# Rescheduling of the output-projection tail and feed-forward stage: earlier operand loads, operand-sum jobs on a finer step grid, and a later modulation transpose

A Trainium2 kernel in Tile, reviewed for correctness before it was run.

## The reference

~~~python
import jax, jax.numpy as jnp
from jax import lax
import numpy as np
D_MODEL = 1024
BATCH = 1
SEQ = 2048
DEPTH = 1
D_MIX = D_MODEL
D_MLSTM = D_MIX // 2
D_POOL = D_MIX - D_MLSTM
N_MLSTM_HEADS = 4
HEAD_DIM = D_MLSTM // N_MLSTM_HEADS
POOL_WINDOWS = (2, 4, 8, 16)
N_POOL_GROUPS = len(POOL_WINDOWS)
POOL_GROUP_DIM = D_POOL // N_POOL_GROUPS
N_DIRS = 2
N_GATE_COLS = N_DIRS * 2 * N_MLSTM_HEADS
D_IN_PROJ = 4 * D_MLSTM + N_GATE_COLS + D_POOL
D_FF = 4 * D_MODEL
CHUNK = 128
EPS = 1e-6
kernel_name = "hybrid_mlstm_pool_adaln_encoder"
def _rmsnorm(x, g):
    xf = x.astype(jnp.float32)
    y = xf * lax.rsqrt(jnp.mean(xf * xf, axis=-1, keepdims=True) + EPS)
    return (y * g.astype(jnp.float32)).astype(x.dtype)
def _modulate(h, shift, scale):
    return h * (1 + scale[:, None, :]) + shift[:, None, :]
def _mlstm_scan(q, k, v, log_i, log_f):
    B, H, S, Dh = q.shape
    nc = S // CHUNK
    def to_chunks(a):
        a = a.reshape((B, H, nc, CHUNK) + a.shape[3:])
        return jnp.moveaxis(a, 2, 0)
    xs = (to_chunks(q), to_chunks(k), to_chunks(v), to_chunks(log_f), to_chunks(log_i))
    tril = jnp.tril(jnp.ones((CHUNK, CHUNK), dtype=bool))
    def step(carry, inp):
        C, n, m = carry
        q_c, k_c, v_c, lf, li = inp
        b = jnp.cumsum(lf, axis=-1)
        d = b[..., :, None] - b[..., None, :] + li[..., None, :]
        d = jnp.where(tril, d, -jnp.inf)
        inter = b + m[..., None]
        m_t = jnp.maximum(inter, jnp.max(d, axis=-1))
        w = jnp.exp(d - m_t[..., None])
        a = jnp.exp(inter - m_t)
        s = jnp.einsum('bhtd,bhsd->bhts', q_c, k_c) * w
        num = (jnp.einsum('bhts,bhse->bhte', s, v_c)
               + a[..., None] * jnp.einsum('bhtd,bhde->bhte', q_c, C))
        den = jnp.sum(s, axis=-1) + a * jnp.einsum('bhtd,bhd->bht', q_c, n)
        h = num / jnp.maximum(jnp.abs(den), jnp.exp(-m_t))[..., None]
        b_last = b[..., -1]
        g = b_last[..., None] - b + li
        m_new = jnp.maximum(b_last + m, jnp.max(g, axis=-1))
        decay = jnp.exp(b_last + m - m_new)
        wk = jnp.exp(g - m_new[..., None])
        C_new = decay[..., None, None] * C + jnp.einsum('bhs,bhsd,bhse->bhde', wk, k_c, v_c)
        n_new = decay[..., None] * n + jnp.einsum('bhs,bhsd->bhd', wk, k_c)
        return (C_new, n_new, m_new), h
    init = (jnp.zeros((B, H, Dh, Dh), jnp.float32),
            jnp.zeros((B, H, Dh), jnp.float32),
            jnp.zeros((B, H), jnp.float32))
    _, hs = lax.scan(step, init, xs)
    return jnp.moveaxis(hs, 0, 2).reshape(B, H, S, Dh)
def _multiscale_pool(u, w_pool, pool_scale):
    B, S, _ = u.shape
    uf = u.astype(jnp.float32).reshape(B, S, N_POOL_GROUPS, POOL_GROUP_DIM)
    prefix = jnp.concatenate([jnp.zeros_like(uf[:, :1]), jnp.cumsum(uf, axis=1)], axis=1)
    t = jnp.arange(S)
    means = []
    for gi, win in enumerate(POOL_WINDOWS):
        lo = jnp.clip(t - win // 2, 0, S)
        hi = jnp.clip(t + win // 2, 0, S)
        p = prefix[:, :, gi]
        cnt = (hi - lo).astype(jnp.float32)
        means.append((p[:, hi] - p[:, lo]) / cnt[None, :, None])
    pooled = jnp.stack(means, axis=2)
    mixed = (pooled - uf).astype(u.dtype)
    y = jnp.einsum('bsgc,gce->bsge', mixed, w_pool).reshape(B, S, D_POOL)
    return y * pool_scale
def _mixer(h, w_in, b_igate, b_fgate, g_head, w_pool, pool_scale, w_out):
    B, S, _ = h.shape
    H = N_MLSTM_HEADS
    proj = jnp.einsum('bsd,dp->bsp', h, w_in)
    cuts = [D_MLSTM, 2 * D_MLSTM, 3 * D_MLSTM, 4 * D_MLSTM, 4 * D_MLSTM + N_GATE_COLS]
    q, k, v, o, gates, u = jnp.split(proj, cuts, axis=-1)
    def heads(a):
        return a.reshape(B, S, H, HEAD_DIM).transpose(0, 2, 1, 3).astype(jnp.float32)
    qh = heads(q) * (HEAD_DIM ** -0.5)
    kh = heads(k)
    vh = heads(v)
    gates = gates.astype(jnp.float32).reshape(B, S, N_DIRS, 2, H).transpose(2, 3, 0, 4, 1)
    log_i = gates[:, 0] + b_igate.astype(jnp.float32)[:, None, :, None]
    log_f = jax.nn.log_sigmoid(gates[:, 1] + b_fgate.astype(jnp.float32)[:, None, :, None])
    def flip(a):
        return jnp.flip(a, axis=2)
    h_fwd = _mlstm_scan(qh, kh, vh, log_i[0], log_f[0])
    h_bwd = flip(_mlstm_scan(flip(qh), flip(kh), flip(vh), flip(log_i[1]), flip(log_f[1])))
    hm = h_fwd + h_bwd
    hm = hm * lax.rsqrt(jnp.mean(hm * hm, axis=-1, keepdims=True) + EPS)
    hm = hm * g_head.astype(jnp.float32).reshape(H, 1, HEAD_DIM)
    hm = hm.transpose(0, 2, 1, 3).reshape(B, S, D_MLSTM)
    y_a = (jax.nn.sigmoid(o.astype(jnp.float32)) * hm).astype(h.dtype)
    y_b = _multiscale_pool(u, w_pool, pool_scale)
    y = jnp.concatenate([y_a, y_b], axis=-1)
    return jnp.einsum('bsm,md->bsd', y, w_out)
def setup_inputs(seed: int = 0) -> dict:
    key = jax.random.key(seed)
    ks = jax.random.split(key, 17)
    f32 = jnp.float32
    H = N_MLSTM_HEADS
    def nrm(k, shape, scale):
        return jax.random.normal(k, shape, f32) * scale
    x = nrm(ks[0], (BATCH, SEQ, D_MODEL), 1.0)
    c = nrm(ks[1], (BATCH, D_MODEL), 1.0)
    w_ada = nrm(ks[2], (DEPTH, D_MODEL, 6 * D_MODEL), D_MODEL ** -0.5)
    b_ada = nrm(ks[3], (DEPTH, 6 * D_MODEL), 0.02)
    g_mix = 1.0 + nrm(ks[4], (DEPTH, D_MODEL), 0.05)
    w_in = nrm(ks[5], (DEPTH, D_MODEL, D_IN_PROJ), D_MODEL ** -0.5)
    b_igate = nrm(ks[6], (DEPTH, N_DIRS, H), 0.1)
    b_fgate = (jnp.broadcast_to(jnp.linspace(3.0, 6.0, H, dtype=f32), (DEPTH, N_DIRS, H))
               + nrm(ks[7], (DEPTH, N_DIRS, H), 0.1))
    g_head = 1.0 + nrm(ks[8], (DEPTH, D_MLSTM), 0.05)
    w_pool = nrm(ks[9], (DEPTH, N_POOL_GROUPS, POOL_GROUP_DIM, POOL_GROUP_DIM), POOL_GROUP_DIM ** -0.5)
    pool_scale = 1.0 + nrm(ks[10], (DEPTH, D_POOL), 0.1)
    w_out = nrm(ks[11], (DEPTH, D_MIX, D_MODEL), D_MIX ** -0.5)
    g_ffn = 1.0 + nrm(ks[12], (DEPTH, D_MODEL), 0.05)
    w_ff1 = nrm(ks[13], (DEPTH, D_MODEL, D_FF), D_MODEL ** -0.5)
    w_ff2 = nrm(ks[14], (DEPTH, D_FF, D_MODEL), D_FF ** -0.5)
    g_final = 1.0 + nrm(ks[15], (D_MODEL,), 0.05)
    return {"x": x, "c": c, "w_ada": w_ada, "b_ada": b_ada, "g_mix": g_mix, "w_in": w_in,
            "b_igate": b_igate, "b_fgate": b_fgate, "g_head": g_head, "w_pool": w_pool,
            "pool_scale": pool_scale, "w_out": w_out, "g_ffn": g_ffn, "w_ff1": w_ff1,
            "w_ff2": w_ff2, "g_final": g_final}
def reference(x, c, w_ada, b_ada, g_mix, w_in, b_igate, b_fgate, g_head, w_pool,
              pool_scale, w_out, g_ffn, w_ff1, w_ff2, g_final):
    c_act = jax.nn.silu(c)
    for l in range(DEPTH):
        mod = c_act @ w_ada[l] + b_ada[l]
        sh1, sc1, gt1, sh2, sc2, gt2 = jnp.split(mod, 6, axis=-1)
        h = _modulate(_rmsnorm(x, g_mix[l]), sh1, sc1)
        x = x + gt1[:, None, :] * _mixer(h, w_in[l], b_igate[l], b_fgate[l], g_head[l],
                                         w_pool[l], pool_scale[l], w_out[l])
        h = _modulate(_rmsnorm(x, g_ffn[l]), sh2, sc2)
        a = jnp.square(jax.nn.relu(jnp.einsum('bsd,df->bsf', h, w_ff1[l])))
        x = x + gt2[:, None, :] * jnp.einsum('bsf,fd->bsd', a, w_ff2[l])
    return _rmsnorm(x, g_final)
_drawn_inputs = setup_inputs
def setup_inputs(seed=0):
    import zlib
    import numpy as np
    out = dict(_drawn_inputs(seed))
    spreads = {}
    factors = {'b_igate': 8.0, 'g_head': 5.602}
    for name, (base, spread) in spreads.items():
        noise = np.random.default_rng([zlib.crc32(name.encode()), seed]).standard_normal(out[name].shape)
        drawn = base * np.exp(spread * noise) if base else spread * noise
        out[name] = __import__('jax').numpy.asarray(drawn.astype(out[name].dtype))
    for name, factor in factors.items():
        out[name] = (out[name] * factor).astype(out[name].dtype)
    return out
~~~

## The kernel before

This version passed the check below.

Parts that the change does not touch are left out, as marked.

~~~python
from contextlib import ExitStack
import concourse.bass as bass
import concourse.tile as tile
from concourse import mybir
from concourse.masks import make_identity
from concourse._compat import with_exitstack
F32 = mybir.dt.float32
F32R = mybir.dt.float32r
BF16 = mybir.dt.bfloat16
AF = mybir.ActivationFunctionType
ALU = mybir.AluOpType
PSUM = bass.MemoryType.PSUM
DRAM = bass.MemoryType.DRAM
P = 128
D = 1024
T = 2048
KT = D // P
NT = T // P
NB = T // 512
H = 4
DFF = 4096
NF = DFF // P
EPS = 1e-6
WIN = (2, 4, 8, 16)
NEG = -1.0e30
EVERY = 2
MODS = (range(16, 20), range(20, 28), range(28, 38), range(38, 48))
VG = 272
@with_exitstack
def block_kernel(ctx, tc, x, x_t, cb, w_ada, b_ada, g_mix, g_ffn, g_head, p_scale, w_col, w_vg,
# ... lines 31 to 35 left out
    dram = ctx.enter_context(tc.tile_pool(name="dram", bufs=1, space=DRAM))
    const = ctx.enter_context(tc.tile_pool(name="const", bufs=1))
    big = ctx.enter_context(tc.tile_pool(name="big", bufs=7))
    mix = ExitStack()
    big8 = mix.enter_context(tc.tile_pool(name="big8", bufs=1))
    wq = mix.enter_context(tc.tile_pool(name="wq", bufs=2))
    wp = mix.enter_context(tc.tile_pool(name="wp", bufs=2))
    psA = mix.enter_context(tc.tile_pool(name="psA", bufs=2, space=PSUM))
    def raw(name, n=D):
        t = wp.tile([P, D], F32, tag="raw", name=name, bufs=3)
        return t[:, :n]
    def evt(name):
        return wp.tile([P, 528], F32, tag="ev", name=name, bufs=3)
    def mm(name):
        return psA.tile([P, 512], F32, tag="mm", name=name)
    def tp(name):
        return psA.tile([P, 512], F32, tag="tp", name=name)
    ident = const.tile([P, P], F32, name="ident")
    make_identity(nc, ident)
    ones = const.tile([P, P], F32, name="ones")
    gp.memset(ones, 1.0)
    mhalf = const.tile([P, 4], F32, name="mhalf")
    gp.memset(mhalf, -0.5)
    def small(name, src, n):
        t = const.tile([P, n], F32, name=name)
        dma(t, src)
        return t
    c_bc = wp.tile([P, D], F32, tag="bc", name="c_bc", bufs=1)
# ... lines 64 to 67 left out
    mod = const.tile([P, 48], F32, name="mod")
    s1 = const.tile([P, KT], F32, name="s1")
    s2 = const.tile([P, KT], F32, name="s2")
    G2 = const.tile([P, 2, P], F32, name="G2")
    rstd2 = const.tile([P, NT], F32, name="rstd2")
# ... lines 73 to 75 left out
    qk_d = [[dram.tile([P, 2, 512], F32, name=f"qkd{h}_{b}") for b in range(NB)] for h in range(H)]
    kw_d = [[dram.tile([P, 4, P], F32, name=f"kwd{h}_{b}") for b in range(NB)] for h in range(H)]
    v_d = [dram.tile([H, P, 4, 129], F32, name=f"vd{b}") for b in range(NB)]
    o_d = [dram.tile([P, H, 512], F32, name=f"od{b}") for b in range(NB)]
    hm_d = [dram.tile([P, H, 512], F32, name=f"hmd{b}") for b in range(NB)]
    yb_d = [dram.tile([P, 4, 512], F32, name=f"ybd{b}") for b in range(NB)]
    ua_d = dram.tile([H * NT, 2, 2, P], F32, name="uad")
    mod_d = dram.tile([48, P], F32, name="modd")
    wo_d = [dram.tile([P, D], F32, name=f"wod{g}") for g in range(4)]
    xa_d = [[dram.tile([P, 2, D], F32, name=f"xad{c}_{q}") for q in range(8)] for c in range(4)]
    h2_d = [dram.tile([P, KT, 512], F32, name=f"h2d{b}") for b in range(NB)]
    th_d = [dram.tile([4, P, 4, 512], F32, name=f"thd{s}") for s in range(2)]
    tw_d = [dram.tile([7, P, 4, 512], F32, name=f"twd{c}") for c in range(4)]
    a_d = [[dram.tile([4, P, 7, 4, P], F32, name=f"ad{c}_{s}") for s in range(2)] for c in range(4)]
    def mod_col(j, w=None):
# ... lines 91 to 94 left out
        ve.tensor_tensor(mod[:, j:j + 1], mod[:, j:j + 1], bada[:, j:j + 1], ALU.add)
    def rstd_of(dst, ss, n):
        m = dst.shape[1]
        gp.tensor_scalar(dst, ss, 1.0 / n, EPS, ALU.mult, ALU.add)
        gp.tensor_tensor(dst, dst, mhalf[:, :m], ALU.pow)
    Hh, Hl = [None] * NB, [None] * NB
    with tc.tile_pool(name="pv", bufs=1) as pv, tc.tile_pool(name="psV", bufs=2, space=PSUM) as psV:
        sgc = pv.tile([P, D], F32, tag="xt", name="sgc", bufs=4)
# ... lines 103 to 114 left out
        def h_tiles(b):
            Hh[b] = big.tile([P, KT, 512], F32R, tag="big", name=f"Hh{b}")
            Hl[b] = (big8 if b == NB - 1 else big).tile([P, KT, 512], F32R, tag="big", name=f"Hl{b}")
        def first_block():
            ts = []
            for i in range(4):
                t = pv.tile([P, D], F32, tag="xt", name=f"xt{i}", bufs=4)
# ... lines 122 to 127 left out
        def later_block(b):
# ... lines 129 to 136 left out
            for q in range(4):
                t = pv.tile([P, 2, 512], F32, tag="xt", name=f"xk{b}_{q}", bufs=4)
# ... lines 139 to 146 left out
        def split_k(b, k, src):
            hf = pv.tile([P, 512], F32, tag="hf", name=f"hf{b}_{k}", bufs=2)
# ... lines 149 to 160 left out
        def vg_weights():
            for p2 in range(KT // 2):
                r = raw(f"vg{p2}", 2 * VG).rearrange("p (a n) -> p a n", a=2)
                dma(r, w_vg[:, 2 * p2:2 * p2 + 2, :])
                hh = pv.tile([P, 2, VG], F32R, name=f"vgh{p2}")
                hl = pv.tile([P, 2, VG], F32R, name=f"vgl{p2}")
# ... lines 167 to 170 left out
            for p4 in range(KT // 4):
                r = raw(f"v2{p4}").rearrange("p (a n) -> p a n", a=4)
                dma(r, w_v2[:, 4 * p4:4 * p4 + 4, :])
                hh = wq.tile([P, 4, 256], F32R, tag="whi", name=f"v2h{p4}")
                hl = wq.tile([P, 4, 256], F32R, tag="wlo", name=f"v2l{p4}")
# ... lines 176 to 180 left out
        def vg_mm(i, k):
# ... lines 182 to 184 left out
            elif k == 0 and i == 3:
                vacc[i] = (tp(f"vgp{i}"), psV.tile([P, 512], F32, tag="v2", name=f"v2p{i}"))
            elif k == 0:
                vacc[i] = (psV.tile([P, 512], F32, tag="vg", name=f"vgp{i}"),
                           psV.tile([P, 512], F32, tag="v2", name=f"v2p{i}"))
# ... lines 190 to 208 left out
        for k in range(KT):
            if k % 2 == 0:
                ada = big.tile([P, 4, D], F32, tag="big", name=f"ada_{k}")
# ... lines 212 to 233 left out
    gc = gstack.enter_context(tc.tile_pool(name="gc", bufs=1))
    vcol = gc.tile([P, P], F32, name="vcol")
    wkcol = gc.tile([P, P], F32, name="wkcol")
    emcol = gc.tile([P, P], F32, name="emcol")
    decb = gc.tile([P, P], F32, name="decb")
    def gate_rows(pg):
        def gt(name, n=P):
            return pg.tile([P, n], F32, name=name)
# ... lines 242 to 265 left out
        rows = pg.tile([1, 4, P], F32, name="g_rows")
# ... lines 267 to 316 left out
    def col_weights(ci):
        r = raw(f"wr{ci}").rearrange("p (k n) -> p k n", k=KT)
        dma(r, w_col[ci])
        hh = wq.tile([P, KT, P], F32R, tag="whi", name=f"wh{ci}")
        hl = wq.tile([P, KT, P], F32R, tag="wlo", name=f"wl{ci}")
# ... lines 322 to 334 left out
    def mod_row(j0):
        return mod_d[j0:j0 + KT, :].rearrange("(o a) n -> o (a n)", o=1).broadcast_to([P, D])
    with tc.tile_pool(name="pu", bufs=2) as pu, tc.tile_pool(name="psU", bufs=2, space=PSUM) as psU:
        wpl = pu.tile([P, 4, P], F32, name="wpl", bufs=1)
        dma(wpl, w_pool)
        edgec = pu.tile([P, 64], F32, name="edgec", bufs=1)
        dma(edgec, edge)
        pgs = ExitStack()
        pg = pgs.enter_context(tc.tile_pool(name="pg", bufs=1))
        gates = gate_rows(pg)
        w = col_weights(15)
        for g in (3, 2, 1, 0):
            win = WIN[g]
            hw = win // 2
            u = pu.tile([P, T + 16], F32, tag="u", name=f"u{g}")
            gp.memset(u[:, 0:8], 0.0)
            gp.memset(u[:, T + 8:T + 16], 0.0)
            for b in range(NB):
                cg = col_mm(12 + g, b, w)
                while True:
                    try:
                        next(cg)
                    except StopIteration as e:
                        ps = e.value
                        break
                if b or g < 3:
                    next(gates, None)
                sc.copy(u[:, 8 + 512 * b:8 + 512 * b + 512], ps)
                if b == 1:
                    wn = col_weights(11 + g if g else 4)
            w = wn
            s = pu.tile([P, T + 16], F32, tag="s", name=f"s{g}", bufs=1)
# ... lines 367 to 375 left out
            ve.tensor_tensor(s[:, T - 8:T], s[:, T - 8:T], edgec[:, 16 * g + 8:16 * g + 16], ALU.mult)
            ve.scalar_tensor_tensor(s, s, 1.0 / win, u[:, 8:8 + T], ALU.mult, ALU.subtract)
            for b in range(NB):
                dma(yb_d[b][:, g, :], s[:, 512 * b:512 * b + 512])
# ... lines 380 to 382 left out
            for n in range(2):
                ps = psU.tile([P, 512], F32, tag="y", name=f"wof{g}_{n}")
                pe.matmul(ps, wpl[:, g], wr[:, 512 * n:512 * n + 512], start=True, stop=True)
                e = evt(f"woe{g}_{n}")[:, :512]
                sc.copy(e, ps)
                dma(wo_d[g][:, 512 * n:512 * n + 512], e)
            for j in MODS[g]:
                mod_col(j)
        pgs.close()
        for k in range(KT):
            ve.scalar_tensor_tensor(s2[:, k:k + 1], mod[:, 32 + k:33 + k], 1.0, gffn[:, k:k + 1],
                                    ALU.add, ALU.mult)
        mt = tp("modT")
        pe.transpose(mt[0:48, 0:P], mod, ident)
        me = evt("modTe")
        sc.copy(me[0:48, 0:P], mt[0:48, 0:P])
        dma(mod_d, me[0:48, 0:P])
    with tc.tile_pool(name="ps_", bufs=2) as sp, tc.tile_pool(name="psS", bufs=1, space=PSUM) as psS:
        def qk_proj(h, C):
            def k_post(b, ps):
                vt = sp.tile([P, 4, 129], F32, tag="va", name=f"va{h}_{b}", bufs=2)
                dma(vt, v_d[b][h])
                e = evt(f"k{h}_{b}")[:, :512]
                sc.copy(e, ps)
                dma(qk_d[h][b][:, 1, :], e)
                yield
                pt = tp(f"kn{h}_{b}")
                for j in range(4):
                    pe.transpose(pt[:, j * P:(j + 1) * P], e[:, j * P:(j + 1) * P], ident)
                pt = pt.rearrange("p (c e) -> p c e", c=4)
                r0 = h * NT + 4 * b
                kf = evt(f"kf{h}_{b}")[:, :512].rearrange("p (c e) -> p c e", c=4)
                kb = sp.tile([P, 4, P], F32, tag="kb", name=f"kb{h}_{b}", bufs=1)
                r1 = r0 + 64
# ... lines 417 to 420 left out
                for j0 in (3, 1):
                    kv = psS.tile([P, 2, 256], F32, tag="kv", name=f"kvb{h}_{4 * b + j0}")
                    for j in (j0, j0 - 1):
                        c = 4 * b + j
                        if c == 0:
                            break
                        kvj = kv[:, j0 - j, 0:129]
                        pe.matmul(kvj, kb[:, j], vt[:, j], start=True, stop=True)
                        Cn = sp.tile([P, 129], F32, tag="Cb", name=f"Cb{h}_{c}", bufs=17)
                        if c == NT - 1:
                            ve.tensor_copy(Cn, kvj)
                        else:
                            ve.scalar_tensor_tensor(Cn, C[c], decb[:, r1 + j:r1 + j + 1], kvj,
                                                    ALU.mult, ALU.add)
                        C[c - 1] = Cn
                    yield
            def q_post(b, ps):
                e = evt(f"q{h}_{b}")[:, :512]
                sc.mul(e, ps, float(P) ** -0.5)
                dma(qk_d[h][b][:, 0, :], e)
            p = iter(())
            if h == 0:
                wk_, wq_ = wn, col_weights(0)
            else:
                wq_, wk_ = col_weights(h), col_weights(4 + h)
            for n in range(2 * NB):
                is_k = (n < NB) == (h == 0)
                b = NB - 1 - n % NB if is_k else n % NB
                g = col_mm(4 + h if is_k else h, b, wk_ if is_k else wq_)
                while True:
                    try:
                        next(g)
                    except StopIteration as e:
                        ps = e.value
                        break
                    next(p, None)
                    yield
                for _ in p:
# ... lines 459 to 466 left out
        def scan(h, Cb):
            X = {}
            def s0(c):
                b, j = divmod(c, 4)
                if c % 2 == 0:
                    sl = slice(j * P, (j + 2) * P)
                    q2 = sp.tile([P, 2, 2 * P], F32, tag="q2", name=f"q2{h}_{c}")
                    dma(q2, qk_d[h][b][:, :, sl])
                    w2 = sp.tile([P, 2, P], F32, tag="w2", name=f"w2{h}_{c}")
                    dma(w2, kw_d[h][b][:, j:j + 2, :])
                    v2 = sp.tile([P, 2, 129], F32, tag="v2", name=f"v2{h}_{c}")
# ... lines 478 to 481 left out
                ua = sp.tile([P, 2, 2, P], F32, tag="ua", name=f"ua{h}_{c}", bufs=4)
# ... lines 483 to 486 left out
            def s1(c):
                x_ = X[c]
                W, A = x_["W"], x_["A"]
# ... lines 490 to 496 left out
                S = psS.tile([P, 512], F32, tag="S", name=f"S{h}_{c}")
# ... lines 498 to 500 left out
            def s2(c):
# ... lines 502 to 505 left out
                num = psS.tile([P, 2, 256], F32, tag="num", name=f"n{h}_{c}", bufs=2)
# ... lines 507 to 511 left out
                if c < NT - 1:
                    pe.matmul(num[:, 1, 0:129], A[:, 1], Cb[c], start=False, stop=True)
                    kv = psS.tile([P, 2, 256], F32, tag="kv", name=f"kvf{h}_{c}")[:, 0, 0:129]
                    pe.matmul(kv, x_["w"], v, start=True, stop=True)
                    Cn = sp.tile([P, 129], F32, tag="Cf", name=f"Cf{h}_{c}")
# ... lines 517 to 521 left out
                den = sp.tile([P, 2], F32, tag="den", name=f"den{h}_{c}")
# ... lines 523 to 527 left out
                if a == 0:
                    X["hm"] = sp.tile([P, 2, P], F32, tag="hm", name=f"hm{h}_{c}", bufs=2)
                    X["ss"] = sp.tile([P, 2], F32, tag="ss", name=f"hss{h}_{c}")
# ... lines 531 to 533 left out
                jk = sp.tile([P, P], BF16, tag="jk", name=f"jk{h}_{c}", bufs=1)
# ... lines 535 to 539 left out
            def s3(c):
                b, j = divmod(c, 4)
                hm = X[c]["hm"]
                pt = tp(f"hT{h}_{c}")
                pe.transpose(pt[:, 0:P], hm[:, 0], ident)
                pe.transpose(pt[:, P:2 * P], hm[:, 1], ident)
                if j == 1:
                    X["e"] = sp.tile([P, 512], F32, tag="hme", name=f"hme{h}_{b}", bufs=1)
# ... lines 548 to 554 left out
            s1(0)
            for c in range(NT + 2):
                if c + 2 < NT:
                    s0(c + 2)
                if c + 1 < NT:
                    s1(c + 1)
                yield
                if c < NT:
                    s2(c)
                yield
                if 2 <= c and c % 2 == 1:
                    s3(c - 2)
                yield
        def o_proj(h):
            w = col_weights(8 + h)
            for b in range(NB):
                ps = yield from col_mm(8 + h, b, w)
                e = evt(f"o{h}_{b}")[:, :512]
                sc.copy(e, ps)
                dma(o_d[b][:, h, :], e)
        def chain(*gs):
            for g in gs:
                yield from g
        Cb = [None] * NT
        for _ in qk_proj(0, Cb):
            pass
        for h in range(H):
            Cn = [None] * NT
            if h + 1 < H:
                fill = qk_proj(h + 1, Cn)
            else:
                fill = chain(*(o_proj(i) for i in range(H)))
            n = 0
            for _ in scan(h, Cb):
                n += 1
                if n % EVERY == 0:
                    next(fill, None)
            for _ in fill:
                pass
            Cb = Cn
    gstack.close()
    mix.close()
    BANK = "xywzxwz"
    NP = len(BANK)
    with (tc.tile_pool(name="pe2", bufs=8) as pe2, tc.tile_pool(name="pal", bufs=8) as pal,
          tc.tile_pool(name="pf", bufs=1) as pf, tc.tile_pool(name="psF", bufs=2, space=PSUM) as psF):
        def e2(name):
            return pe2.tile([P, 512], F32, tag="e2", name=name)
        def r4(name):
            return pf.tile([P, D], F32, tag="r4", name=name, bufs=6)
        def row(name, src):
            t = pf.tile([P, D], F32, tag="row", name=name)
            dma(t, src)
            return t
        def j4(name):
            return pf.tile([P, 512], F32, tag="s2", name=name, bufs=8)
        def bank(c, name):
            return psF.tile([P, 512], F32, tag=c, name=name)
        def split(src, name):
            hl = pal.tile([P, 4, P], F32R, tag="al", name=f"{name}l")
            hh = pf.tile([P, 4, P], F32R, tag="ah", name=f"{name}h", bufs=8)
            s3 = src.rearrange("p (k n) -> p k n", k=4)
            sc.copy(hh, s3)
            ve.tensor_tensor(hl, s3, asf(hh), ALU.subtract)
            return hh, hl
        def b_operand(src, name):
            t = big.tile([P, 2, 4, 512], F32R, tag="big", name=name)
            for k in range(0, 4, 2):
                r = r4(f"r{name}_{k}").rearrange("p (k n) -> p k n", k=2)
                dma(r, src[:, k:k + 2])
                sc.copy(t[:, 0, k:k + 2], r)
                ve.tensor_tensor(t[:, 1, k:k + 2], r, asf(t[:, 0, k:k + 2]), ALU.subtract)
            return t
        def b_sums(load, stores):
            rows = [r4(f"j{n}") for n in range(2)]
            t = [r[:, 512 * n:512 * n + 512] for r in rows for n in range(2)]
            b11, b12, b21, b22 = t
            load(t)
            for _ in range(4):
                yield
            for dst, x_, y_, n in ((b11, b12, b11, 0), (b12, b22, b12, 2), (b22, b22, b11, 1),
                                   (b21, b21, b22, 3)):
                ve.tensor_tensor(dst, x_, y_, ALU.subtract)
                dma(stores[n], dst)
                yield
        def h_sums(s, k):
            lo, hi = h2_d[2 * s], h2_d[2 * s + 1]
            def load(t):
                for n, src in enumerate((lo[:, k], hi[:, k], lo[:, 4 + k], hi[:, 4 + k])):
                    dma(t[n], src)
            return b_sums(load, [th_d[s][n, :, k] for n in range(4)])
        def w_sums(c, k):
            lo, hi = w_2[8 * c + k], w_2[8 * c + 4 + k]
            def load(t):
                for n, src in enumerate((lo[:, 0:512], lo[:, 512:], hi[:, 0:512], hi[:, 512:])):
                    dma(t[n], src)
                    gp.tensor_tensor(t[n], t[n], gt2[:, 512 * (n % 2):512 * (n % 2) + 512], ALU.mult)
                for n, place in ((0, 0), (2, 4), (3, 6)):
                    dma(tw_d[c][place, :, k], t[n])
            return b_sums(load, [tw_d[c][n, :, k] for n in (3, 1, 2, 5)])
        def h_src(s):
            lo, hi, t = h2_d[2 * s], h2_d[2 * s + 1], th_d[s]
            return [lo[:, 0:4], t[1], t[2], t[0], lo[:, 4:8], t[3], hi[:, 4:8]]
        def w_src(c):
            return [tw_d[c][n] for n in range(NP)]
        woh, wol = {}, {}
        def out_weights():
            gt1 = row("gt1", mod_row(16))
            for q in (1, 0):
                hh = big.tile([P, 4, D], F32R, tag="big", name=f"woh{q}")
                hl = big.tile([P, 4, D], F32R, tag="big", name=f"wol{q}")
                for r in range(4):
                    w = r4(f"wo{q}_{r}")
                    dma(w, w_o[r] if q == 0 else wo_d[r])
                    ve.tensor_tensor(w, w, gt1, ALU.mult)
                    sc.copy(hh[:, r], w)
                    ve.tensor_tensor(hl[:, r], w, asf(hh[:, r]), ALU.subtract)
                    woh[4 * q + r], wol[4 * q + r] = hh[:, r], hl[:, r]
        Y, XR = {}, {}
        def y_prep(i):
            b, j = divmod(i, 4)
            def load(name, src):
                t = j4(f"{name}{i}")
                dma(t.rearrange("p (k n) -> p k n", k=4), src[b][:, :, j * P:(j + 1) * P])
                return t
            ob, hb, yb = load("ob", o_d), load("hb", hm_d), load("yb", yb_d)
            sc.activation(ob, ob, AF.Sigmoid)
            ve.tensor_tensor(hb, hb, ob, ALU.mult)
            Y[i] = split(hb, f"ya{i}"), split(yb, f"yb{i}")
        def out_mm(i):
            (ah, al), (bh, bl) = Y.pop(i)
            acc = [bank("wz"[n], f"op{i}_{n}") for n in range(2)]
            for q in range(KT):
                k = (q + 4) % KT
                yh, yl = (bh[:, k - 4], bl[:, k - 4]) if q < 4 else (ah[:, k], al[:, k])
                for m, (y, w) in enumerate(((yh, woh), (yh, wol), (yl, woh))):
                    for n in range(2):
                        pe.matmul(acc[n], y, w[k][:, n * 512:n * 512 + 512], start=q == 0 and m == 0,
                                  stop=q == KT - 1 and m == 2)
            return acc
        def out_post(i, acc):
            xt = r4(f"xo{i}")
            dma(xt, x[i * P:(i + 1) * P, :])
            for n in range(2):
                s_ = slice(n * 512, n * 512 + 512)
                ve.tensor_tensor(xt[:, s_], acc[n], xt[:, s_], ALU.add)
            dma(xa_d[0][4 * (i // 8) + i % 4][:, i // 4 % 2], xt)
            junk = e2(f"xj{i}").bitcast(BF16)
            sc.activation(junk, xt, AF.Square, accum_out=rstd2[:, i:i + 1])
            rstd_of(rstd2[:, i:i + 1], rstd2[:, i:i + 1], D)
            xr = r4(f"xr{i}")
            ve.tensor_scalar(xr, xt, rstd2[:, i:i + 1], None, ALU.mult)
            XR[i] = xr
        def tile_T(i):
            b, j = divmod(i, 4)
            src = XR.pop(i)
            for q in range(2):
                pt = bank("xy"[q], f"h2T{i}_{q}")
                for r in range(4):
                    k = 4 * q + r
                    pe.transpose(pt[:, r * P:(r + 1) * P], src[:, k * P:(k + 1) * P], ident)
                hf = e2(f"h2f{i}_{q}")
                for r in range(4):
                    k = 4 * q + r
                    sc.activation(hf[:, r * P:(r + 1) * P], pt[:, r * P:(r + 1) * P], AF.Identity,
                                  bias=mod[:, 24 + k:25 + k], scale=s2[:, k:k + 1])
                dma(h2_d[b][:, 4 * q:4 * q + 4, j * P:(j + 1) * P], hf.rearrange("p (r n) -> p r n", r=4))
        def product(ps, A, B, start):
            (ah, al), (bh, bl) = A, (B[:, 0], B[:, 1])
            for k in range(4):
                for n, (a, b) in enumerate(((ah, bh), (ah, bl), (al, bh))):
                    pe.matmul(ps, a[:, k], b[:, k], start=start and k == 0 and n == 0,
                              stop=k == 3 and n == 2, skip_group_check=not start)
        class First:
            def __init__(self, s, c, i):
                self.s, self.c, self.i = s, c, i
                self.name = f"f{s}{c}{i}"
            def prep(self):
                n, A = self.name, []
                self.A = A
                lo, hi = r4(f"{n}w0"), r4(f"{n}w1")
                dma(lo, w_1[8 * self.c + self.i])
                dma(hi, w_1[8 * self.c + 4 + self.i])
                a11, a12, a21, a22 = lo[:, :512], lo[:, 512:], hi[:, :512], hi[:, 512:]
                def s_(k):
                    return pf.tile([P, 512], F32, tag="s2", name=f"{n}s{k}", bufs=8)
                A.append(split(a11, f"{n}0"))
                yield
                s1, s2_ = s_(1), s_(2)
                ve.tensor_tensor(s1, a21, a22, ALU.add)
                ve.tensor_tensor(s2_, s1, a11, ALU.subtract)
                A.append(split(s2_, f"{n}1"))
                yield
                s3 = s_(3)
                ve.tensor_tensor(s3, a11, a21, ALU.subtract)
                A.append(split(s3, f"{n}2"))
                yield
                A.append(split(s1, f"{n}3"))
                yield
                A.append(split(a12, f"{n}4"))
                yield
                A.append(split(a22, f"{n}5"))
                yield
                ve.tensor_tensor(s2_, a12, s2_, ALU.subtract)
                A.append(split(s2_, f"{n}6"))
                yield
            def post(self, p, ps):
                n = self.name
                def relu2(dst, src):
                    sc.activation(dst, src, AF.Relu)
                    sc.activation(dst, dst, AF.Square)
                def store(o, t):
                    dma(a_d[self.c][self.s][:, :, o, self.i, :].rearrange("j p t -> p j t"),
                        t.rearrange("p (j t) -> p j t", j=4))
                if p == 0:
                    self.m1 = e2(f"{n}m")
                    sc.copy(self.m1, ps)
                elif p == 1:
                    self.u2 = e2(f"{n}u")
                    ve.tensor_tensor(self.u2, ps, self.m1, ALU.add)
                elif p == 2:
                    self.u3 = self.m1
                    ve.tensor_tensor(self.u3, ps, self.u2, ALU.add)
                elif p == 3:
                    self.c22 = e2(f"{n}c22")
                    ve.tensor_tensor(self.c22, ps, self.u3, ALU.add)
                    relu2(self.c22, self.c22)
                    store(5, self.c22)
                elif p == 4:
                    self.c11 = e2(f"{n}c11")
                    relu2(self.c11, ps)
                    store(0, self.c11)
                elif p == 5:
                    self.c21 = self.u3
                    ve.tensor_tensor(self.c21, ps, self.u2, ALU.add)
                    relu2(self.c21, self.c21)
                    store(4, self.c21)
                else:
                    c12 = self.u2
                    ve.tensor_tensor(c12, ps, self.u2, ALU.add)
                    relu2(c12, c12)
                    def sums():
                        t1, t3 = e2(f"{n}t1"), e2(f"{n}t3")
                        ve.tensor_tensor(t1, c12, self.c22, ALU.add)
                        store(3, t1)
                        ve.tensor_tensor(t3, self.c11, c12, ALU.subtract)
                        store(2, t3)
                        t2 = c12
                        ve.tensor_tensor(t2, t1, self.c11, ALU.subtract)
                        store(1, t2)
                        t4 = e2(f"{n}t4")
                        ve.tensor_tensor(t4, self.c21, t2, ALU.subtract)
                        store(6, t4)
                    return sums
        class Second:
            def __init__(self, c, s, j):
                self.c, self.s, self.j = c, s, j
                self.q = 4 * s + j
                self.name = f"g{c}{s}{j}"
            def prep(self):
                n, A = self.name, []
                self.A = A
                self.acc = [r4(f"{n}acc{h}") for h in range(2)]
                for p in range(NP):
                    r = pf.tile([P, 512], F32, tag="s2", name=f"{n}r{p}", bufs=8)
                    dma(r, a_d[self.c][self.s][self.j, :, p].rearrange("p i t -> p (i t)"))
                    A.append(split(r, f"{n}{p}"))
                    if p == 2:
                        for h in range(2):
                            dma(self.acc[h], xa_d[self.c][self.q][:, h])
                    yield
            def post(self, p, ps):
                n, acc = self.name, self.acc
                c11, c12, c21, c22 = (acc[h][:, 512 * g:512 * g + 512] for h in range(2) for g in range(2))
                def add(dst, src):
                    ve.tensor_tensor(dst, src, dst, ALU.add)
                if p == 0:
                    self.m1 = e2(f"{n}m")
                    sc.copy(self.m1, ps)
                elif p == 1:
                    self.u2 = e2(f"{n}u")
                    ve.tensor_tensor(self.u2, ps, self.m1, ALU.add)
                elif p == 2:
                    self.u3 = self.m1
                    ve.tensor_tensor(self.u3, ps, self.u2, ALU.add)
                elif p == 3:
                    add(self.u3, ps)
                    add(c21, self.u2)
                    add(c12, self.u2)
                    add(c22, self.u3)
                elif p == 4:
                    add(c11, ps)
                elif p == 5:
                    add(c21, ps)
                    if self.c == 3:
                        self.final(1)
                    else:
                        dma(xa_d[self.c + 1][self.q][:, 1], acc[1])
                else:
                    add(c12, ps)
                    if self.c == 3:
                        self.final(0)
                    else:
                        dma(xa_d[self.c + 1][self.q][:, 0], acc[0])
            def final(self, h):
                dst = self.acc[h]
                t = 8 * self.s + 4 * h + self.j
                ss = pf.tile([P, 1], F32, tag="ss", name=f"ss{t}", bufs=2)
                junk = e2(f"fj{t}").bitcast(BF16)
                sc.activation(junk, dst, AF.Square, accum_out=ss)
                rstd_of(ss, ss, D)
                for g in range(2):
                    q = slice(512 * g, 512 * g + 512)
                    ve.scalar_tensor_tensor(dst[:, q], dst[:, q], ss, gfin[:, q], ALU.mult, ALU.mult)
                    dma(out[t * P:(t + 1) * P, q], dst[:, q])
        sets = [([First(s, c, i) for c in range(4) for i in range(4)], h_src(s), f"hb{s}") for s in range(2)]
        sets += [([Second(c, s, j) for s in range(2) for j in range(4)], w_src(c), f"wb{c}") for c in range(4)]
        quads = [(q, m) for m in range(len(sets)) for q in sets[m][0]]
        jobs = {k: (h_sums, 1, k) for k in range(4)}
        jobs.update({4 + (5 * n) // 3: (w_sums, n // 4, n % 4) for n in range(16)})
        HB = []
        out_weights()
        y_prep(0)
        y_prep(1)
        work = iter(())
        for i in range(NT):
            acc = out_mm(i)
            if i == NT - 1:
                for p in (3, 4):
                    HB.append(b_operand(h_src(0)[p], f"hb0_{p}"))
            out_post(i, acc)
            if i + 2 < NT:
                y_prep(i + 2)
            if i:
                tile_T(i - 1)
            if 8 <= i < 12:
                for _ in work:
                    pass
                work = h_sums(0, i - 8)
                next(work)
            elif i >= 12:
                for _ in work:
                    pass
                if i < NT - 1:
                    HB.append(b_operand(h_src(0)[i - 12], f"hb0_{i - 12}"))
        ops = {0: HB}
        for _ in quads[0][0].prep():
            pass
        for p in (5, 6):
            HB.append(b_operand(h_src(0)[p], f"hb0_{p}"))
        tile_T(NT - 1)
        gt2 = row("gt2", mod_row(40))
        gfin = None
        active = []
        for n, (q, m) in enumerate(quads):
            if m == 2 and gfin is None:
                gfin = row("gfin", g_fin.broadcast_to([P, D]))
            if n in jobs:
                f, *args = jobs[n]
                active.append(f(*args))
            last = n + 1 < len(quads) and quads[n + 1][1] != m
            nxt = quads[n + 1][0].prep() if n + 1 < len(quads) else iter(())
            if last:
                ops[m + 1] = []
            q.ps = {}
            for p in range(NP):
                if p < 4:
                    q.ps[BANK[p]] = bank(BANK[p], f"{q.name}{BANK[p]}")
                ps = q.ps[BANK[p]]
                product(ps, q.A[p], ops[m][p], p < 4)
                after = q.post(p, ps)
                next(nxt, None)
                if after:
                    after()
                if last:
                    ops[m + 1].append(b_operand(sets[m + 1][1][p], f"{sets[m + 1][2]}_{p}"))
                for job in active:
                    next(job, None)
_OUT = (T, D)
def _layout(a):
    import numpy as np
    def cols(v):
        return np.ascontiguousarray(v.reshape(-1, P).T)
    w_in = a["w_in"][0].reshape(KT, P, 2576).transpose(1, 0, 2)
    order = list(range(0, 1024, P)) + list(range(1536, 2048, P)) + list(range(2064, 2576, P))
    edge = np.ones((4, 16), np.float32)
    for g, w in enumerate(WIN):
        h = w // 2
        for t in range(h):
            edge[g, t] = w / (t + h)
        for t in range(8):
            cnt = min(8 - t, h) + h
            edge[g, 8 + t] = w / cnt
    bg = np.stack([np.repeat(a["b_igate"][0].reshape(-1), NT),
                   np.repeat(a["b_fgate"][0].reshape(-1), NT)], axis=1)
    d = {
        "x": a["x"][0],
# ... lines 952 to 962 left out
        "w_o": a["w_out"][0].reshape(KT, P, D),
        "w_1": a["w_ff1"][0].reshape(KT, P, NF, P).transpose(2, 1, 0, 3).reshape(NF, P, D),
        "w_2": a["w_ff2"][0].reshape(NF, P, D),
        "w_pool": a["w_pool"][0].transpose(2, 0, 1),
# ... lines 967 to 971 left out
def kernel(**inputs):
# ... lines 973 to 975 left out
    nc = bacc.Bacc("TRN2", target_bir_lowering=False, num_devices=1)
    arrays, args = {}, []
    for name, v in _layout({k: np.asarray(v) for k, v in inputs.items()}).items():
        arrays[f"in_{name}"] = v
        args.append(nc.dram_tensor(f"in_{name}", v.shape, mybir.dt.from_np(v.dtype),
                                   kind="ExternalInput").ap())
    args.append(nc.dram_tensor("out_0_dram", _OUT, F32, kind="ExternalOutput").ap())
    with tile.TileContext(nc) as tc:
        block_kernel(tc, *args)
    r = run_bass_kernel_spmd(nc, [arrays], core_ids=[0])
    return r.results[0]["out_0_dram"].reshape(1, T, D)
~~~

## The change

The change aims to keep the tensor engine fed where the output projection hands over to the Strassen-style feed-forward. Row loads for `First` and `Second` move into `load()` methods called ahead of `prep()`, and the last tile's transpose and the `modT` transpose slide into busier stretches. The `h_sums` and `w_sums` jobs start on a grid of product steps, nine apart, with a gap around the quad that loads new operands. `b_sums` writes its differences into fresh `j4` tiles instead of overwriting its input rows.

~~~diff
--- before.py
+++ after.py
@@ -391,13 +391,8 @@
         pgs.close()
         for k in range(KT):
             ve.scalar_tensor_tensor(s2[:, k:k + 1], mod[:, 32 + k:33 + k], 1.0, gffn[:, k:k + 1],
                                     ALU.add, ALU.mult)
-        mt = tp("modT")
-        pe.transpose(mt[0:48, 0:P], mod, ident)
-        me = evt("modTe")
-        sc.copy(me[0:48, 0:P], mt[0:48, 0:P])
-        dma(mod_d, me[0:48, 0:P])
     with tc.tile_pool(name="ps_", bufs=2) as sp, tc.tile_pool(name="psS", bufs=1, space=PSUM) as psS:
         def qk_proj(h, C):
             def k_post(b, ps):
                 vt = sp.tile([P, 4, 129], F32, tag="va", name=f"va{h}_{b}", bufs=2)
@@ -577,8 +572,13 @@
                 yield from g
         Cb = [None] * NT
         for _ in qk_proj(0, Cb):
             pass
+        mt = tp("modT")
+        pe.transpose(mt[0:48, 0:P], mod, ident)
+        me = evt("modTe")
+        sc.copy(me[0:48, 0:P], mt[0:48, 0:P])
+        dma(mod_d, me[0:48, 0:P])
         for h in range(H):
             Cn = [None] * NT
             if h + 1 < H:
                 fill = qk_proj(h + 1, Cn)
@@ -626,17 +626,18 @@
                 ve.tensor_tensor(t[:, 1, k:k + 2], r, asf(t[:, 0, k:k + 2]), ALU.subtract)
             return t
         def b_sums(load, stores):
             rows = [r4(f"j{n}") for n in range(2)]
-            t = [r[:, 512 * n:512 * n + 512] for r in rows for n in range(2)]
-            b11, b12, b21, b22 = t
+            b11, b12, b21, b22 = t = [r[:, 512 * n:512 * n + 512] for r in rows for n in range(2)]
             load(t)
             for _ in range(4):
                 yield
-            for dst, x_, y_, n in ((b11, b12, b11, 0), (b12, b22, b12, 2), (b22, b22, b11, 1),
-                                   (b21, b21, b22, 3)):
-                ve.tensor_tensor(dst, x_, y_, ALU.subtract)
-                dma(stores[n], dst)
+            T = {}
+            for n in (0, 2, 1, 3):
+                x_, y_ = {0: (b12, b11), 2: (b22, b12), 1: (b22, T.get(0)), 3: (b21, T.get(1))}[n]
+                T[n] = j4(f"t{n}")
+                ve.tensor_tensor(T[n], x_, y_, ALU.subtract)
+                dma(stores[n], T[n])
                 yield
         def h_sums(s, k):
             lo, hi = h2_d[2 * s], h2_d[2 * s + 1]
             def load(t):
@@ -728,14 +729,18 @@
         class First:
             def __init__(self, s, c, i):
                 self.s, self.c, self.i = s, c, i
                 self.name = f"f{s}{c}{i}"
+            def load(self):
+                self.rows = []
+                for r in range(2):
+                    t = r4(f"{self.name}w{r}")
+                    dma(t, w_1[8 * self.c + 4 * r + self.i])
+                    self.rows.append(t)
             def prep(self):
                 n, A = self.name, []
                 self.A = A
-                lo, hi = r4(f"{n}w0"), r4(f"{n}w1")
-                dma(lo, w_1[8 * self.c + self.i])
-                dma(hi, w_1[8 * self.c + 4 + self.i])
+                lo, hi = self.rows
                 a11, a12, a21, a22 = lo[:, :512], lo[:, 512:], hi[:, :512], hi[:, 512:]
                 def s_(k):
                     return pf.tile([P, 512], F32, tag="s2", name=f"{n}s{k}", bufs=8)
                 A.append(split(a11, f"{n}0"))
@@ -810,16 +815,24 @@
             def __init__(self, c, s, j):
                 self.c, self.s, self.j = c, s, j
                 self.q = 4 * s + j
                 self.name = f"g{c}{s}{j}"
+            def load(self):
+                self.rows = []
+                for p in range(3):
+                    self.load_a(p)
+            def load_a(self, p):
+                r = j4(f"{self.name}r{p}")
+                dma(r, a_d[self.c][self.s][self.j, :, p].rearrange("p i t -> p (i t)"))
+                self.rows.append(r)
             def prep(self):
                 n, A = self.name, []
                 self.A = A
                 self.acc = [r4(f"{n}acc{h}") for h in range(2)]
                 for p in range(NP):
-                    r = pf.tile([P, 512], F32, tag="s2", name=f"{n}r{p}", bufs=8)
-                    dma(r, a_d[self.c][self.s][self.j, :, p].rearrange("p i t -> p (i t)"))
-                    A.append(split(r, f"{n}{p}"))
+                    if p + 3 < NP:
+                        self.load_a(p + 3)
+                    A.append(split(self.rows[p], f"{n}{p}"))
                     if p == 2:
                         for h in range(2):
                             dma(self.acc[h], xa_d[self.c][self.q][:, h])
                     yield
@@ -869,50 +882,52 @@
                     dma(out[t * P:(t + 1) * P, q], dst[:, q])
         sets = [([First(s, c, i) for c in range(4) for i in range(4)], h_src(s), f"hb{s}") for s in range(2)]
         sets += [([Second(c, s, j) for s in range(2) for j in range(4)], w_src(c), f"wb{c}") for c in range(4)]
         quads = [(q, m) for m in range(len(sets)) for q in sets[m][0]]
-        jobs = {k: (h_sums, 1, k) for k in range(4)}
-        jobs.update({4 + (5 * n) // 3: (w_sums, n // 4, n % 4) for n in range(16)})
+        jobs = [(h_sums, 1, k) for k in range(4)] + [(w_sums, c, k) for c in range(4) for k in range(4)]
+        jobs = {9 * n + (18 if n > 10 else 0): job for n, job in enumerate(jobs)}
         HB = []
-        out_weights()
+        def token_operand(p):
+            HB.append(b_operand(h_src(0)[p], f"hb0_{p}"))
         y_prep(0)
         y_prep(1)
+        out_weights()
         work = iter(())
         for i in range(NT):
+            if i == NT - 1:
+                for n in range(2):
+                    quads[n][0].load()
             acc = out_mm(i)
             if i == NT - 1:
+                tile_T(i - 1)
                 for p in (3, 4):
-                    HB.append(b_operand(h_src(0)[p], f"hb0_{p}"))
+                    token_operand(p)
+                for _ in quads[0][0].prep():
+                    pass
+                out_post(i, acc)
+                break
             out_post(i, acc)
             if i + 2 < NT:
                 y_prep(i + 2)
             if i:
                 tile_T(i - 1)
-            if 8 <= i < 12:
+            if i >= 8:
                 for _ in work:
                     pass
-                work = h_sums(0, i - 8)
-                next(work)
-            elif i >= 12:
-                for _ in work:
-                    pass
-                if i < NT - 1:
-                    HB.append(b_operand(h_src(0)[i - 12], f"hb0_{i - 12}"))
-        ops = {0: HB}
-        for _ in quads[0][0].prep():
-            pass
+                if i < 12:
+                    work = h_sums(0, i - 8)
+                    next(work)
+                else:
+                    token_operand(i - 12)
         for p in (5, 6):
-            HB.append(b_operand(h_src(0)[p], f"hb0_{p}"))
-        tile_T(NT - 1)
+            token_operand(p)
         gt2 = row("gt2", mod_row(40))
         gfin = None
+        ops = {0: HB}
         active = []
         for n, (q, m) in enumerate(quads):
             if m == 2 and gfin is None:
                 gfin = row("gfin", g_fin.broadcast_to([P, D]))
-            if n in jobs:
-                f, *args = jobs[n]
-                active.append(f(*args))
             last = n + 1 < len(quads) and quads[n + 1][1] != m
             nxt = quads[n + 1][0].prep() if n + 1 < len(quads) else iter(())
             if last:
                 ops[m + 1] = []
@@ -927,8 +942,15 @@
                 if after:
                     after()
                 if last:
                     ops[m + 1].append(b_operand(sets[m + 1][1][p], f"{sets[m + 1][2]}_{p}"))
+                if n == 0 and p == 1:
+                    tile_T(NT - 1)
+                if p == 4 and n + 2 < len(quads):
+                    quads[n + 2][0].load()
+                if NP * n + p in jobs:
+                    f, *args = jobs[NP * n + p]
+                    active.append(f(*args))
                 for job in active:
                     next(job, None)
 _OUT = (T, D)
 def _layout(a):
~~~

## The check

The check is the build for the chip, then a run in the instruction-level simulator with its race detector on. The run must end, and the outputs must be finite and agree with the reference within bounds. The ways it can end:

A. it passes
B. a data race: two accesses to the same memory (SBUF, PSUM or DRAM) that nothing orders, a PSUM bank conflict among them
C. a semaphore race: a wait that different increments can meet, or an increment or clear that is not ordered with a wait and can change what the wait sees
D. deadlock or hang: instructions wait on each other for ever, whether the build finds the cycle, the simulator stops, or the run times out
E. NaN or inf turns up in an output or on the way
F. wrong values: finite, but they differ from the reference by more than the check allows
G. a read of memory that was never written or still holds another tile's data, or an access out of bounds
H. the build refuses the kernel: no space, an operand or instruction that the hardware rules do not allow, or a check of the builder such as low-precision accumulation
I. the chip stops the program with an error

## The review, before the run

**Order of h2_d writes and reads (highest risk).** `tile_T(15)` is the only writer of `h2_d[3][:, :, 384:512]`, since `divmod(15, 4)` gives block 3, column tile 3. Before the change it ran ahead of the quad loop. Now it runs under `if n == 0 and p == 1: tile_T(NT - 1)`.

The jobs dictionary maps job 0 to key `9 * 0 = 0`, and job 0 is `(h_sums, 1, 0)`. In quad 0 at p = 0, `if NP * n + p in jobs` is true. The generator is appended, and `next(job, None)` runs it in that same step.

The first `next` of `b_sums` executes `load(t)` before any yield; the four idle yields come after it. For s = 1, `hi` is `h2_d[3]`, and the load fetches `hi[:, 0]` and `hi[:, 4]` over all 512 columns. Columns 384 to 511 of both are written one step later in program order.

Dependencies follow program order. The late store therefore becomes a write-after-read that waits for the load, so the stale read is guaranteed and properly ordered. It is not a race. The block's earlier tiles 12 to 14 are written, so the DRAM tile exists and only a quarter of each row is unwritten. In the simulator those bytes are NaN.

The NaN lies in the slices that the load reads for `b12` and `b22`. If nothing stopped it, it would then reach T0 (`b12 - b11`), T2, T1 and T3, and the stores to `th_d[1][0..3, :, 0]`. Quad 15 would load those as operands for set 1, and the outputs for the second half of the tokens would be NaN. Jobs 1 to 3 start at t = 9, 18 and 27, after the transpose, so only k = 0 is hit.

**b_sums arithmetic.** T0 = b12−b11, T2 = b22−b12, T1 = b22−T0, T3 = b21−T1. These equal the old in-place results, and the `T.get` entries are set before they are used. The local `T` hides the global only inside this function. Safe.

**`r4` slots (6).**
- At i = 15: `xr14`, four prefetched rows and one operand row make 6. `tile_T(14)` then frees one.
- In quad 0: `f001` (2), the job (2) and `xr15` make 5. `xr15` goes at p = 1, and the p = 4 load brings the count to 6.
- Steady state in the first sets: two row pairs (4) and one job (2) make 6.
- A job uses 8 steps and starts are at least 9 apart, so jobs never overlap.
- Quad 15 covers t = 105 to 111, while jobs run at 90–97 and then from 117. Four rows plus two operand rows fit.
- Second sets: two accumulator pairs plus operand rows, as before.

**`s2` slots (8).** In the second sets, at p = 4, two rows of the next quad remain and three more are loaded, making 5. No job runs there, since the last one starts at t = 189 and set 2 starts at t = 224. In the first sets there are three `s_` tiles and at most three T tiles. Safe.

**`big`, `al` and `ah`.** Operands 3 and 4 are created after `out_mm(15)`, when the four weight tiles have had their last use. `prep()` of quad 0 also follows `out_mm(15)`, so seven splits fit in eight slots. No slot cycle found.

**PSUM.** `tile_T(15)` in quad 0 takes the second `x` and `y` buffers and frees them without depending on later products. `modT` uses the `tp` tag, whose pool is still open; the scan phase holds 4 + 4 banks. Safe.

**`mod_d` and `row`.** All `mod_col` calls precede the moved transpose, and `mod_row` reads come much later. `gfin` follows the last use of `gt2`. Safe.

**`load` and `prep` pairing.** Quads 0 and 1 are loaded before the loop and quad n+2 at p = 4 of quad n. Each `a_d` block is complete long before `load_a` reads it. Safe.

**Least trust:** the t = 0 job against the transpose at p = 1. NaN is the likelier report, because `h2_d` is a float32 DRAM tile and its unwritten bytes are NaN in the simulator. An explicit unwritten-read report is the alternative.

A 3%, B 1%, C 1%, D 3%, E 56%, F 4%, G 30%, H 1%, I 1%.

Forecast: E.

## The result

The version produced NaN or inf.

~~~text
NonfiniteError: h2d3_185 has 16384 nan elements, 25%
~~~

## The repair

A later version passed the same check. Against the failing version:

~~~diff
--- before.py
+++ after.py
@@ -878,19 +878,19 @@
                 rstd_of(ss, ss, D)
                 for g in range(2):
                     q = slice(512 * g, 512 * g + 512)
                     ve.scalar_tensor_tensor(dst[:, q], dst[:, q], ss, gfin[:, q], ALU.mult, ALU.mult)
                     dma(out[t * P:(t + 1) * P, q], dst[:, q])
         sets = [([First(s, c, i) for c in range(4) for i in range(4)], h_src(s), f"hb{s}") for s in range(2)]
         sets += [([Second(c, s, j) for s in range(2) for j in range(4)], w_src(c), f"wb{c}") for c in range(4)]
         quads = [(q, m) for m in range(len(sets)) for q in sets[m][0]]
         jobs = [(h_sums, 1, k) for k in range(4)] + [(w_sums, c, k) for c in range(4) for k in range(4)]
-        jobs = {9 * n + (18 if n > 10 else 0): job for n, job in enumerate(jobs)}
+        jobs = {2 + 9 * n + (18 if n > 10 else 0): job for n, job in enumerate(jobs)}
         HB = []
         def token_operand(p):
             HB.append(b_operand(h_src(0)[p], f"hb0_{p}"))
         y_prep(0)
         y_prep(1)
         out_weights()
         work = iter(())
         for i in range(NT):
             if i == NT - 1:
~~~

## Why

**The late writer.** Block 3 of the normalised activations, `h2_d[3]`, is filled by four calls of `tile_T`. From `b, j = divmod(i, 4)`, tiles 12 to 15 write columns 0–127, 128–255, 256–383 and 384–511 of all eight k rows. Tiles 12, 13 and 14 are transposed in trips 13, 14 and 15 of the output-projection loop. The change moved the fourth call into the quad loop, under `if n == 0 and p == 1: tile_T(NT - 1)`.

**The early reader.** The change also moved job starts to a grid of product steps: `jobs = {9 * n + (18 if n > 10 else 0): job ...}`. Entry 0 is `(h_sums, 1, 0)`, so its key is 0. At n = 0, p = 0 the test `if NP * n + p in jobs` holds. The job is appended and advanced at once by `next(job, None)`.

`b_sums` calls `load(t)` before its first yield; the four idle yields come after it. The load issues the DMAs from `lo[:, k], hi[:, k], lo[:, 4 + k], hi[:, 4 + k]` with k = 0 and `hi = h2_d[3]`. The store of columns 384–511 is traced at p = 1, after this read.

Dependencies are drawn from the order of the code, so that store can only wait for the read and cannot feed it. The version before ran `tile_T(NT - 1)` ahead of the whole quad loop, so its job at n = 0 read a finished block.

**The arithmetic of the message.** One slice `hi[:, k]` is 128 × 512 = 65536 elements. The missing columns are 128 × 128 = 16384, which is 25%. Both figures match `h2d3_185 has 16384 nan elements, 25%`. Counted over the whole tile, the hole would be 131072 elements, so the count points to a read of one k row. The NaN is the simulator's fill of memory never written; no arithmetic produced it.

**The repair.** It changes one line, to `2 + 9 * n + (18 if n > 10 else 0)`. Job 0 now starts at step 2, that is n = 0, p = 2, after the transpose at p = 1. Its load then follows the store in code order and becomes an ordinary read-after-write dependency. This is a cure, because the missing quarter is now written before it is read.

The other nineteen jobs move by two steps as well, which the fault did not require. Jobs 1 to 3 already started at steps 9, 18 and 27. An offset of 1 should also be enough, because in step 1 the `tile_T` line stands above the job test (not run).

**Lines with no part in it.** These are the fresh `j4` tiles in `b_sums`, the `load`/`prep` split in `First` and `Second`, the moved `modT` transpose, and the order of `out_weights()` and `y_prep`. The repair leaves all of them as they were, and the later version passed.

**Not settled.** The message does not say whether `hi[:, 0]` or `hi[:, 4]` was caught; both have the same hole. The meaning of the suffix `_185` is not shown either.

## On a chip

By the code, yes: the job would read columns 384–511 of two k rows before they are stored, take whatever those DRAM bytes held, and write sums made from them to `th_d[1]` at k = 0. Unless those bytes happened to hold the right values, output tile 15 would be wrong, with no error raised by anything in the code. Tile 11 shares the sums, but finite stale terms cancel there except for rounding, since `c11` and `c21` do not depend on `b12` and `b22` in exact arithmetic; a non-finite stale value could spoil both tiles. This rests on the order of the code alone; no chip run is shown, and nothing shown says what unwritten DRAM holds there.

## The review in hindsight

The review was right in cause and letter. The deciding step was to evaluate the first key, "The jobs dictionary maps job 0 to key `9 * 0 = 0`", and then to see that "The first `next` of `b_sums` executes `load(t)` before any yield". With those two facts, the transpose at p = 1 is one step too late. The review also explained why this is an ordered stale read and not a race.

It has a real flaw in how far the damage spreads: "the outputs for the second half of the tokens would be NaN". In `First`, tokens are columns of the moving operand, and each product keeps its columns apart. Columns 384–511 end in the j = 3 slice of `a_d`. Only `Second(c, 1, 3)` reads that slice, and its `final` writes tiles `8 * self.s + 4 * h + self.j`, that is 11 and 15. That is 256 of the 1024 tokens in that half. The letter does not depend on it.

## What to carry to other kernels

When a producer is moved later into a loop and consumers are put on a new step grid in the same change, write down the step of the last write and the step of the first read for each shared buffer. Evaluate the schedule's first entry with real numbers, and remember that a generator runs everything up to its first yield when it is first advanced. Dependencies that follow program order deliver a write's data only to reads placed after it; a read traced too early is ordered, but it is ordered wrongly. When a non-finite count appears, divide it by the sizes of the slices read: here 128 × 128 out of 128 × 512 is the size of one column tile of one k row, and the order of the code says which tile it is.
